# A change to a kernel

A Trainium2 kernel in raw Bass. Each change is traced through the code before it is run; then its result is given, and at the end why.

## The inputs

From the reference program:

~~~python
D_MODEL = 1024
BATCH = 1
SEQ = 256
DEPTH = 2
MEM_TOKENS = 256
GRID_W = 64
A_HEADS = 4
A_HEAD_DIM = D_MODEL // 8
A_WIDTH = A_HEADS * A_HEAD_DIM
A_CONV = 5
A_CHUNK = 128
B_HEADS = 8
B_HEAD_DIM = D_MODEL // 16
B_WIDTH = B_HEADS * B_HEAD_DIM
NA_ROWS = 8
NA_COLS = 16
C_HEADS = 8
C_HEAD_DIM = D_MODEL // 16
C_WIDTH = C_HEADS * 2 * C_HEAD_DIM
Q_BLOCK = 128
X_HEADS = 4
X_HEAD_DIM = D_MODEL // X_HEADS
FFN_HIDDEN = -(-8 * D_MODEL // (3 * 256)) * 256
ROPE_THETA = 10000.0
LN_EPS = 1e-5
DEEPNORM_ALPHA = (2 * DEPTH) ** 0.25
DEEPNORM_BETA = (8 * DEPTH) ** -0.25
N_EVEN = (DEPTH + 1) // 2
N_ODD = DEPTH // 2
EVEN_IN = 4 * A_WIDTH + 4 * A_HEADS + 3 * B_WIDTH
STATE_NEG = -1e30
CTX_LEN = 256
HEAD_DIM = 64
GROUP_W = D_MODEL // 4
N_HEADS = GROUP_W // HEAD_DIM
N_KV_HEADS = N_HEADS // 2
GQ = N_HEADS // N_KV_HEADS
KV_W = N_KV_HEADS * HEAD_DIM
IN_W = 5 * GROUP_W + 2 * (GROUP_W + 2 * KV_W)
SHORT_CONV = 3
CONF_CONV = 31
WINDOW = 128
N_EXPERTS = 16
EPS = 1e-6
def setup_inputs(seed=0):
    out = dict(first_inputs(seed))
    for name, value in second_inputs(seed + 1).items():
        if name != "x":
            out[name + "_2"] = value
    return out
def setup_inputs(seed=0):
    import zlib
    import numpy as np
    out = dict(_drawn_inputs(seed))
    spreads = {}
    factors = {'even_rpb': 8.0,
     'odd_lambda': 7.376,
     'odd_subln_g': 7.491,
     'ada_b_2': 3.68,
     'norm1_g_2': 8.0,
     'norm2_g_2': 45.183,
     'conv_b_b_2': 64.0,
     'conv_ln_g_2': 200.0,
     'conv_ln_b_2': 200.0,
     'sink_2': 8.0,
     'q_norm_g_2': 189.024,
     'k_norm_g_2': 64.0,
     'final_g_2': 200.0,
     'conv_b_w_2': 3.478}
    for name, (base, spread) in spreads.items():
        noise = np.random.default_rng([zlib.crc32(name.encode()), seed]).standard_normal(out[name].shape)
        drawn = base * np.exp(spread * noise) if base else spread * noise
        out[name] = __import__('jax').numpy.asarray(drawn.astype(out[name].dtype))
    for name, factor in factors.items():
        out[name] = (out[name] * factor).astype(out[name].dtype)
    return out
~~~

## The kernel

This version passes the check below. Parts that the changes do not touch are left out, as marked.

~~~python
import math
from contextlib import ExitStack
import numpy as np
import concourse.bass as bass
from concourse import mybir
F32 = mybir.dt.float32
F32R = mybir.dt.float32r
ALU = mybir.AluOpType
ACT = mybir.ActivationFunctionType
AX = mybir.AxisListType
P = 128
D = 1024
KC = D // P
SEQ = 256
T2 = SEQ // P
DEPTH = 2
# ... lines 17 to 30 left out
N_HEADS = 4
# ... lines 32 to 62 left out
    def block(key, mat, n0, n1, kc=KC):
# ... lines 64 to 66 left out
    def matrix(key, mat, kc=KC):
# ... lines 68 to 86 left out
    for layer in range(DEPTH):
# ... lines 88 to 107 left out
    for layer in range(DEPTH):
# ... lines 109 to 123 left out
    def mark(self, kind, key, n=1):
        self.count[kind] = self.count.get(kind, 0) + n
        assert (kind, key) not in self.seen, (kind, key)
# ... lines 127 to 129 left out
def build(nc, w, out, table, stop=None):
# ... lines 131 to 137 left out
    for key, _ in units:
# ... lines 139 to 145 left out
    with ExitStack() as ctx:
# ... lines 147 to 159 left out
        sink = sb("sink", [P, DEPTH, N_HEADS])
        x, x_r = both("x", [P, 4, D])
        xT, xT_r = both("xT", [P, KC, 2 * SEQ])
# ... lines 163 to 186 left out
        ident = con("ident")
# ... lines 188 to 203 left out
        qT = area(8192, 8, SEQ)
# ... lines 205 to 263 left out
        def ctx_hat(t):
            return xT[:, 4 * (t - 2):4 * (t - 2) + 4, 0:SEQ]
# ... lines 266 to 268 left out
        S = {k: sem(k) for k in EVENTS}
# ... lines 270 to 277 left out
        dve_step = sem("dve_step")
        act_step = sem("act_step")
        pool_step = sem("pool_step")
        def signal(kind, key, n=1):
            marks.mark(kind, key, n)
            return S[kind], n
        def after(kind, key):
            return S[kind], marks.value(kind, key)
# ... lines 286 to 292 left out
        def expert_home(layer, k):
            homes, v = first_homes(layer), ring_pos[unit_at[("experts", layer)]]
            if k < len(homes) and homes[k] != "ring":
# ... lines 296 to 299 left out
                else:
                    at = 4 * int(homes[k][2])
                    room = xT[:, at:at + 4, :].rearrange("p a b -> p (a b)").rearrange("p (c n) -> p c n", c=2)
# ... lines 303 to 315 left out
        def full(key):
            b, n = fills[key]
            return bank_full[b], n
        def freed(key):
            return bank_free[fills[key][0]], 1
        def bank_of(key):
# ... lines 322 to 328 stand in the diff
                         [b_v[:, kb, 64 * h:64 * h + 64] for kb in range(2)],
# ... lines 330 to 335 stand in the diff
        ml_units = [unit("ml", h, None, None, P ** -0.5, [a_v[:, kb, P * h:P * h + P] for kb in range(2)],
                         [(y1T[:, h, :], 0)], parts=[(x_hi[:, h], y1_lo[:, h])]) for h in range(A_HEADS)]
        diff_units = [unit("diff", h, None, None, 64 ** -0.5, [v_rows[:, kb, P * h:P * h + P] for kb in range(2)],
                           [(y1T[:, h, :], 0)]) for h in range(C_HEADS)]
        def diff_probs(u, m):
            return area(1024 * m + 512 * (u["n"] % 2), 2, SEQ)
        def block2_units(layer):
# ... lines 343 to 349 stand in the diff
                                       [[half(qk, 4 * kind + 2, kv, t)] for t in tok], HD ** -0.5,
                                       [v2[:, t // P + i, kind, 64 * kv:64 * kv + 64] for t in tok for i in range(2)],
                                       [(y_hi[64 * (h % 2):64 * (h % 2) + 64, 2 * kind + h // 2, SEQ * s:SEQ * s + SEQ], 64 * (h % 2))],
                                       keys=256 * len(tok), size=1024, bias=con("winmask").rearrange("p (t k) -> p t k", t=2)
# ... lines 354 to 360 stand in the diff
        QK_AT = dict(cq0=0, cq1=1, ck0=2, dq0=4, dq1=5, dk0=6)
        def mem_units(layer):
            return [unit(f"mem{layer}", h, [qT[:, 2 * h, :], qT[:, 2 * h + 1, :]],
                         [[kT[:, 2 * h, :], kT[:, 2 * h + 1, :]]], X_HD ** -0.5,
                         [v_rows[:, kb, X_HD * h:X_HD * h + X_HD] for kb in range(2)],
                         [(y1T[:, 2 * h, :], 0), (y1T[:, 2 * h + 1, :], 0)], parts=[(x_hi[:, c], y1_lo[:, c]) for c in (2 * h, 2 * h + 1)]) for h in range(X_HEADS)]
        @block.tensor
        def _(pe):
            def open_bank(key, b):
                fills[key] = (b, filled[b] + 1)
                if filled[b]:
                    pe.wait_ge(bank_free[b], filled[b])
                filled[b] += 1
                return bank[b]
            dense = [0]
            def dense_bank(key):
                dense[0] += 1
                return open_bank(key, dense[0] % 4)
            side = [0]
            def side_bank(key):
                side[0] += 1
                return open_bank(key, 4 + side[0] % 4)
# ... lines 383 to 389 left out
            def filled_now(key):
                b, n = fills[key]
                last_fill[0] = (bank_full[b], n)
                return bank_full[b], 1
# ... lines 394 to 413 left out
            def project_T_halves(key, src, width=512, new_bank=dense_bank):
                out_banks = [new_bank(key + ("out", j)) for j in range(width // 256)]
                last_out[key] = key + ("out", len(out_banks) - 1)
                for h in range(2):
                    u, hi, lo = split_weights(key, h)
                    for j, b in enumerate(out_banks):
# ... lines 420 to 426 left out
                        if h == 1:
                            mm.then_inc(*filled_now(key + ("out", j)))
# ... lines 429 to 433 left out
            def project_rows_halves(key, src, new_bank=dense_bank):
                out_banks = [new_bank(key + ("out", t)) for t in range(T2)]
                last_out[key] = key + ("out", T2 - 1)
                for h in range(2):
                    u, hi, lo = split_weights(key, h)
                    for t in range(T2):
# ... lines 440 to 444 left out
                        if h == 1:
                            mm.then_inc(*filled_now(key + ("out", t)))
# ... lines 447 to 451 left out
            def project_rows(key, src, kc=KC, new_bank=dense_bank, ready=None, tile_ready=None):
# ... lines 453 to 455 left out
                parts = {}
# ... lines 457 to 472 left out
                for t in range(T2):
# ... lines 474 to 479 left out
                    mm.then_inc(*filled_now(key + ("out", t)))
# ... lines 481 to 494 left out
            def second_halves(key, src=y_parts):
                parts = {}
                for t in range(T2):
                    for nb in range(2):
                        if t == 0:
                            parts[nb] = split_weights(key + (nb,), 1)
                        u, hi, lo = parts[nb]
# ... lines 502 to 512 left out
            def to_T(key, rows, tiles):
                for t in tiles:
                    for h in range(2):
                        b = dense_bank(key + (t, h))
                        for c in range(4):
                            mm = pe.transpose(b[:, P * c:P * c + P], rows(t)[:, (4 * h + c) * P:(4 * h + c + 1) * P], ident)
                        mm.then_inc(*filled_now(key + (t, h)))
# ... lines 520 to 523 left out
            def scores(u):
                parts = 1 if u["keys"] == 256 else 2
                for part in range(parts):
                    b = open_bank(("s",) + u["key"] + (part,), 4 + u["n"] % 2 if parts == 1 else (4, 2)[u["n"] % 2] + part)
                    for t in (range(2) if parts == 1 else [part]):
                        for kb in range(len(u["k"])):
                            at = 256 * (t if parts == 1 else kb)
                            nk = len(u["k"][kb])
                            for c in range(nk):
                                mm = pe.matmul(b[:, at:at + 256], u["q"][c][:, t * P:t * P + P], u["k"][kb][c],
                                               start=(c == 0), stop=(c == nk - 1))
                    mm.then_inc(bank_full[fills[("s",) + u["key"] + (part,)][0]], 1)
            def turn(u):
                pe.wait_ge(*after("probs", u["key"]))
                pr = probs_of(u)
                for part in range(u["keys"] // 256):
                    key = ("pT",) + u["key"] + (part,)
                    b = open_bank(key, (6, 1)[part])
                    for kb in range(2):
                        for t in range(2):
                            mm = pe.transpose(b[:, 256 * kb + P * t:256 * kb + P * t + P],
                                              pr[:, t, (2 * part + kb) * P:(2 * part + kb + 1) * P], ident)
                    mm.then_inc(*filled_now(key))
            def values(u):
                pe.wait_ge(*after("probsT", u["key"]))
                b = open_bank(("o",) + u["key"], 7)
                n = u["keys"] // P
                for i, (_, p0) in enumerate(u["y"]):
                    dv = 64 if u["y"][i][0].shape[0] == 64 else P
                    for kb in range(n):
# ... lines 554 to 559 stand in the diff
                for i in range(len(us) + 1):
                    if i + 2 < len(us):
                        score(us[i + 2])
                    next(beside, None)
                    if i < len(us):
                        turn(us[i])
                    if i:
                        values(us[i - 1])
                    if behind:
                        behind(i)
            pe.wait_ge(*after("ident_in", 0))
            pe.wait_ge(*after("x_in", 0))
            to_T(("xT", "in"), lambda t: x[:, t, :], range(T2))
            pe.wait_ge(*after("xT", ("in", T2 - 1, 1)))
# ... lines 574 to 590 left out
            g = open_bank(("gate_cols",), 7)
            for kind in range(2):
                for d in range(2):
                    for t in range(2):
                        at = 4 * (4 * kind + 2 * d + t)
                        mm = pe.transpose(g[:, at:at + 4], g_max[:, 2 * kind + d, t * P:t * P + P], ident[0:4, 0:4])
            mm.then_inc(bank_full[7], 1)
            def mlstm_scores(h):
                b = open_bank(("cb", h), 6)
# ... lines 600 to 605 left out
                b = open_bank(("s", "ml", h, 0), 4 + h % 2)
# ... lines 607 to 625 left out
            pe.wait_ge(*after("xT", ("mem", T2 - 1, 1)))
# ... lines 627 to 631 left out
            attend(na_units, beside=memory_halves())
            pe.wait_ge(*after("oT", ("na", B_HEADS - 1)))
# ... lines 634 to 636 left out
            def norm_T(i):
                for t in range(T2):
                    for h in range(2):
                        pe.wait_ge(*after("x_ready" if h else "x_half", (i, t)))
                        b = side_bank(("xT", i, t, h))
                        for c in range(4):
                            mm = pe.transpose(b[:, P * c:P * c + P], x[:, t, (4 * h + c) * P:(4 * h + c + 1) * P], ident)
                        mm.then_inc(*filled_now(("xT", i, t, h)))
            def ada_rows(l, g, h):
# ... lines 646 to 648 left out
                else:
                    b = open_bank(key, 5 + g) if g else dense_bank(key)
# ... lines 651 to 657 left out
                else:
                    mm.then_inc(*filled_now(key))
                for j in range(4):
                    last_reader[unit_at[key + (h, j)]] = last_fill[0] if h else (half_read, halves_read[0])
            def ada_T(l, g):
                pe.wait_ge(*after("mods_rows", (l, g)))
                b = open_bank(("modsT", l, g), 4)
                for q in range(4):
                    mm = pe.transpose(b[:, P * q:P * q + P], mods_rows[g % 2][:, P * q:P * q + P], ident)
                mm.then_inc(*filled_now(("modsT", l, g)))
            second_halves(("even_out",))
            for layer in range(DEPTH):
                if layer == 1:
                    pe.wait_ge(*after("xT", (2, T2 - 1, 1)))
                    for b in range(4):
                        project_T(("odd_in", b), x_parts)
                        for j in range(2):
                            i = 2 * b + j
                            pe.wait_ge(*after("proj", ("raw", i)))
                            r = open_bank(("rot", i), 4 + j)
                            pe.matmul(r[:, :], con("rot32"), raw.rearrange("p a b -> p (a b)"), start=True, stop=True)\
                              .then_inc(*filled_now(("rot", i)))
                    for b in (4, 5):
                        project_rows(("odd_in", b), x_parts)
# ... lines 682 to 694 stand in the diff
                        for t in range(T2):
                            for kb in range(2):
                                mm = pe.matmul(b[:, P * t:P * t + P], probsT_of(u)[:, kb, P * t:P * t + P], u["v"][kb],
                                               start=(kb == 0), stop=(kb == 1))
                        mm.then_inc(*filled_now(("o",) + u["key"]))
                    def turn_o(t):
                        for g in range(2):
                            pe.wait_ge(*after("oT", ("o_norm", g, t)))
                            b = dense_bank(("oT", g, t))
                            for h in range(4):
                                mm = pe.transpose(b[:, P * h:P * h + P], o_rows[:, t, 512 * g + P * h:512 * g + P * h + P], ident)
                            mm.then_inc(*filled_now(("oT", g, t)))
# ... lines 707 to 726 left out
                pe.wait_ge(*after("xT", (n0, T2 - 1, 1)))
# ... lines 728 to 734 left out
                def behind_head(i):
                    if i == 1:
                        ada_rows(layer, 0, 1)
                    elif i >= 3:
                        pe.wait_ge(*after("oT", (f"mem{layer}", 1)))
                        next(first)
                attend(mem_units(layer), behind=behind_head)
                pe.wait_ge(*after("oT", (f"mem{layer}", X_HEADS - 1)))
                second_halves(("mem_o", layer))
                norm_T(n0 + 1)
                pe.wait_ge(*after("xT", (n0 + 1, T2 - 1, 1)))
# ... lines 746 to 757 left out
                if layer == DEPTH - 1:
# ... lines 759 to 761 left out
                    for j in range(4):
# ... lines 763 to 767 left out
                        mm.then_inc(*filled_now(("hc", j)))
# ... lines 769 to 775 left out
            for layer in range(DEPTH):
# ... lines 777 to 779 left out
                def gate_rows_of(kind):
                    for s in range(seqs):
                        pe.wait_ge(*after("diag", (layer, kind, s)))
                        for h in range(2):
                            b = dense_bank(("gbc", layer, kind, s, h))
                            pe.matmul(b[:, :], con("ones"), (diag, diag_2)[s][:, 4 * h:4 * h + 4, :].rearrange("p a b -> p (a b)"),
                                      start=True, stop=True).then_inc(*filled_now(("gbc", layer, kind, s, h)))
                def gate_slots():
                    banks = [dense_bank(("gbc", layer, 1, h)) for h in range(2)]
                    pe.wait_ge(*after("sel", 0))
                    for s in range(seqs):
                        pe.wait_ge(*after("diag", (layer, 1, s)))
                        for h in range(2):
                            mm = pe.matmul(banks[h][:, :], sel[:, s] if seqs == 2 else con("ones"),
                                           diag_2[:, 4 * h:4 * h + 4, :].rearrange("p a b -> p (a b)"), start=(s == 0), stop=(s == seqs - 1))
                            if s == seqs - 1:
                                mm.then_inc(*filled_now(("gbc", layer, 1, h)))
# ... lines 797 to 803 left out
                if layer == 0:
# ... lines 805 to 811 left out
                    for j in range(4):
# ... lines 813 to 816 left out
                        mm.then_inc(*filled_now(("h", layer, 0, j)))
# ... lines 818 to 823 left out
                else:
                    for t in range(4):
                        pe.wait_ge(*after("xhat", (layer, 0, t)))
                    for c in range(KC):
# ... lines 828 to 830 left out
                        mm.then_inc(*filled_now(("h", layer, 0, c)))
                    pe.wait_ge(*after("hT", (layer, 0, KC - 2)))
                    pe.wait_ge(*after("hT_odd", (layer, 0, KC - 1)))
                def chunk(name, wb, at, n=n_tok):
# ... lines 835 to 837 left out
                    mm.then_inc(*filled_now(("c", layer, name)))
                def queries(name, wb, j):
# ... lines 840 to 845 left out
                    mm.then_inc(*filled_now(("c", layer, name)))
                def values2(name, wb, at):
# ... lines 848 to 852 left out
                    mm.then_inc(*filled_now(("c", layer, name)))
                def square_sums2(names):
                    for name in names:
# ... lines 856 to 858 left out
                        b = open_bank(("qss", layer, name), 4 + i)
                        pe.matmul(b[:, 0:n], con("blk64"), sq[:, i, 0:n], start=True, stop=True).then_inc(*filled_now(("qss", layer, name)))
                def rotations(names):
                    for name in names:
                        pe.wait_ge(*(after("proj", ("qk", layer, name)) if name[0] == "c" else after("rms", ("qk", layer, name))))
                        b = open_bank(("rot2", layer, name), 6 + int(name[2]))
                        pe.matmul(b[:, 0:SEQ], con("rot16"), qk[:, QK_AT[name], 0:SEQ], start=True, stop=True)\
                          .then_inc(*filled_now(("rot2", layer, name)))
                def turn_conv():
                    for c in range(2):
                        pe.wait_ge(*after("uconv", (layer, c)))
                    for tp in range(seqs):
                        b = open_bank(("u", layer, tp), 4 + tp)
                        for t in range(2):
                            for c in range(2):
                                mm = pe.transpose(b[:, 256 * t + P * c:256 * t + P * c + P],
                                                  sig[:, c, (2 * tp + t) * P:(2 * tp + t + 1) * P], ident)
                        mm.then_inc(*filled_now(("u", layer, tp)))
                for blk, n0, n1 in IN2_BLOCKS:
                    wb = wb0 if (layer, blk) == (0, "b") else w_block(("in2", layer, blk))
                    if blk in "dc":
# ... lines 880 to 888 left out
                        if blk == "d":
# ... lines 890 to 899 left out
                            mm.then_inc(*filled_now(("refold", layer)))
# ... lines 901 to 910 left out
                for c in range(2):
                    b = dense_bank(("ub", layer, c))
                    for t in tiles:
                        mm = pe.transpose(b[:, P * t:P * t + P], u_rows[:, t, P * c:P * c + P], ident)
                    mm.then_inc(*filled_now(("ub", layer, c)))
# ... lines 916 to 922 stand in the diff
                logits = open_bank(("logits", layer), 6)
                n_half = len(tiles)
                def turn_rows(k):
                    nb, t = divmod(k, n_half)
                    pe.wait_ge(*after("x2" if nb else "x2_half", (layer, 0, t) if nb else (layer, t)))
                    b = open_bank(("xr", layer, k), 4 + k % 2)
                    for c in range(4):
                        mm = pe.transpose(b[:, P * c:P * c + P], x[:, t, 512 * nb + P * c:512 * nb + P * c + P], ident)
                    mm.then_inc(*filled_now(("xr", layer, k)))
                def route(k):
# ... lines 933 to 937 left out
                    mm.then_inc(*(signal("routed", (layer, k)) if k < 2 * n_half - 1 else filled_now(("logits", layer))))
                for nb in range(2):
                    wb = w_block(("out2", layer, nb))
                    for t in tiles:
# ... lines 942 to 945 left out
                        mm.then_inc(*filled_now(("out2", layer, nb, "out", t)))
# ... lines 947 to 959 left out
                for t in range(T2):
                    mm = pe.transpose(b[0:R, P * t:P * t + P], aff[:, t].rearrange("p s e -> p (s e)")[:, 0:R], ident)
                mm.then_inc(*filled_now(("affT", layer)))
# ... lines 963 to 965 left out
                for t in range(T2):
                    mm = pe.transpose(b[:, 64 * t:64 * t + R], picked[0:R, P * t:P * t + P], ident[0:R, 0:R])
                mm.then_inc(*filled_now(("posT", layer)))
# ... lines 969 to 1101 left out
        def _(pool):
            pool.dma_start(gate_w[:, :, :], w["even_w_in"][0][:, 2048:2064].rearrange("(c p) n -> p c n", p=P))\
                .then_inc(*signal("gate_w_in", 0, 16))
            pool.dma_start(sink[:, :, :], w["sink_2"].partition_broadcast(P)).then_inc(*signal("sink_in", 0, 16))
            pool.dma_start(router[:, :, :, :].rearrange("p l c e -> p (l c) e"), w["router_w_2"].rearrange("l (c p) e -> p (l c) e", p=P))\
                .then_inc(*signal("router_in", 0, 16))
            def norm_rows_in(i):
                if i == 0:
                    pool.wait_ge(*after("oT", ("na", B_HEADS - 1)))
# ... lines 1111 to 1123 left out
            for i, u in enumerate(split_units):
# ... lines 1125 to 1145 left out
            def link(ins):
                steps[0] += 1
                ins.then_inc(pool_step, 1)
                pool.wait_ge(pool_step, steps[0])
            def gate_diag(layer, kind, seqs):
                for s in range(seqs):
# ... lines 1152 to 1154 left out
                    pool.tensor_tensor(diag_2 if kind or s else diag, ident.unsqueeze(1).to_broadcast([P, KC, P]), g, ALU.mult)\
# ... lines 1156 to 1162 left out
            for layer in range(DEPTH):
# ... lines 1164 to 1166 left out
                for j, v in enumerate((gain[:, 1], shift(layer, 1))):
# ... lines 1168 to 1178 left out
                    pool.wait_ge(*after("x2", (0, 1, 3)))
                    pool.dma_start(g_row[:, 1, :], w["final_g_2"].partition_broadcast(P)).then_inc(*signal("final_row_in", 0, 16))
                for i in range(2):
                    b, c = (y_lo[:, j, 0:SEQ * seqs].rearrange("p (s k) -> p s k", k=SEQ) for j in (i, 2 + i))
                    z = z_pad[:, i, 0:seqs]
                    at = 6 * layer + i
                    pool.wait_ge(*after("ab_in", (layer, 5)))
                    tmp = xT[:, i, 0:SEQ * seqs].rearrange("p (s k) -> p s k", k=SEQ)
                    link(pool.tensor_tensor(z[:, :, 1:1 + SEQ], z[:, :, 1:1 + SEQ], c, ALU.mult))
                    link(pool.tensor_scalar(c, z[:, :, 0:SEQ], col("conv_a", at), None, ALU.mult))
                    for j in (1, 2):
                        link(pool.tensor_scalar(tmp, z[:, :, j:j + SEQ], col("conv_a", at + 2 * j), None, ALU.mult))
                        link(pool.tensor_tensor(c, c, tmp, ALU.add))
                    link(pool.tensor_tensor(b, b, c, ALU.mult))
                pool.sem_inc(*signal("short", layer))
                pool.wait_ge(*after("oT", block2_units(layer)[-1]["key"]))
                gate_diag(layer, 1, seqs)
        @block.scalar
        def _(act):
            steps = [0]
            def link(ins):
                steps[0] += 1
                ins.then_inc(act_step, 1)
                act.wait_ge(act_step, steps[0])
# ... lines 1203 to 1239 left out
            def done(kind, key):
                act.sem_inc(*signal(kind, key))
# ... lines 1242 to 1256 left out
            def norm_T(i):
                for t in range(T2):
                    if i < 5:
                        to_T(("xT", i, t), (i, t), x_hi, t)
# ... lines 1261 to 1267 stand in the diff
                    if u["bias"] is None:
                        key = ("s",) + u["key"] + (0 if parts == 1 else t,)
                        act.wait_ge(*full(key))
                        src = bank_of(key)[:, 0:512] if parts == 2 else bank_of(key)[:, 256 * t:256 * t + 256]
                        scale = u["scale"]
                    else:
                        src, scale = pr[:, t, :], 1.0
                    link(act.activation(pr[:, t, :], src, ACT.Exp, bias=small[:, m, t:t + 1], scale=scale,
                                        accum_out=small[:, m, 2 + t:3 + t]))
                    if u["bias"] is None and (parts == 2 or t == 1):
                        act.sem_inc(*freed(key))
                if u["sink"] is not None:
                    for t in range(2):
                        link(act.activation(small[:, m, 4 + t:5 + t], u["sink"], ACT.Exp, bias=small[:, m, t:t + 1]))
# ... lines 1282 to 1292 stand in the diff
                        exps(us[i])
                    if i:
                        evac_T(us[i - 1])
                    if between and i == 2:
                        between()
                    if beside:
                        beside(i)
# ... lines 1300 to 1302 left out
            for t in range(T2):
                to_T(("xT", "in", t), ("in", t), x_hi, t)
# ... lines 1305 to 1314 left out
            act.activation(g_tmp, g_tmp, ACT.Exp, scale=-1.0).then_inc(*signal("gate_exp", 0))
# ... lines 1316 to 1331 left out
            def mlstm_exps(h):
                act.wait_ge(*after("decay", h))
                for d in range(2):
                    for t in range(2):
                        e = decay[h % 2][:, d, t, :]
                        ins = act.activation(e, e, ACT.Exp, bias=gcols[:, 0, d, t, h:h + 1])
# ... lines 1338 to 1345 left out
            evac_T(ml_units[0])
# ... lines 1347 to 1368 left out
            for layer in range(DEPTH):
                if layer == 1:
# ... lines 1371 to 1389 left out
                    def diff_exps(u):
                        act.wait_ge(*after("nmax", u["key"]))
                        for m in range(2):
                            for t in range(2):
                                key = ("s",) + u["key"] + (m,)
                                link(act.activation(diff_probs(u, m)[:, t, :], bank_of(key)[:, 256 * t:256 * t + 256], ACT.Exp,
                                                    bias=small[:, u["n"] % 2, 2 * m + t:2 * m + t + 1], scale=u["scale"],
# ... lines 1397 to 1399 left out
                    def o_squares(u):
                        h = u["n"]
                        act.wait_ge(*after("oT", ("o_rows", h)))
# ... lines 1403 to 1415 left out
                    for t in range(T2):
                        for g in range(2):
                            act.wait_ge(*full(("oT", g, t)))
                            act.activation(x_hi[:, 4 * g:4 * g + 4, P * t:P * t + P], bank_of(("oT", g, t))[:, :].rearrange("p (a b) -> p a b", a=4),
                                           ACT.Copy, scale=lam[:, 6:7]).then_inc(*signal("y_hi", (g, t)))
# ... lines 1421 to 1493 left out
            for layer in range(DEPTH):
# ... lines 1495 to 1581 left out
                for j, name in enumerate(("ab0", "ab1", "ac0", "ac1")):
# ... lines 1583 to 1593 left out
                act.wait_ge(*full(("ub", layer, 1)))
                for c in range(2):
                    key = ("ub", layer, c)
                    act.wait_ge(*full(key))
                    at = 2 * layer + c
# ... lines 1599 to 1605 stand in the diff
                        act.wait_ge(*after("x2", (layer, 0, t)))
                        act.activation(xhat[:, t, :], x[:, t, :], ACT.Square, accum_out=mv[:, t, 0:1]).then_inc(*signal("ssq_act", (layer, 1, t)))
                    key = ("xr", layer, k)
                    act.wait_ge(*full(key))
# ... lines 1610 to 1637 left out
        def _(dve):
            steps = [0]
            def link(ins):
                steps[0] += 1
                ins.then_inc(dve_step, 1)
                dve.wait_ge(dve_step, steps[0])
            def done(kind, key):
                dve.sem_inc(*signal(kind, key))
            def drop(key):
                dve.sem_inc(*freed(key))
            def ada_T(l, g):
# ... lines 1649 to 1652 left out
                bias = cols[:, at:at + 16].rearrange("p (j q) -> p j q", j=4).unsqueeze(3).to_broadcast([P, 4, 4, 2])
                dst = mods_all[:, l, 16 * g:16 * g + 16, :].rearrange("p (j q) s -> p j q s", j=4)
                link(dve.tensor_tensor(dst, src, bias, ALU.add))
                drop(key)
# ... lines 1657 to 1660 left out
            def modulation(layer):
                for kind, name in enumerate(("n1", "n2")):
# ... lines 1663 to 1667 left out
            def residual_norm(i, key):
# ... lines 1669 to 1676 left out
                for t in range(T2):
# ... lines 1678 to 1683 left out
                    for nb in range(2):
                        b = bank_of(key + (nb, "out", t))[:, :]
                        centred.append(step(dve.scalar_tensor_tensor(b, b, mv[:, t, 0:1], ln_row[:, 0, 512 * nb:512 * nb + 512],
# ... lines 1687 to 1696 left out
                    for nb in range(2):
                        drop(key + (nb, "out", t))
            def rest_T(key, event, hi, lo, t):
                for h in range(2):
# ... lines 1701 to 1704 left out
                    drop(key + (h,))
                    done("xT", event + (h,))
            def norm_T(i):
                for t in range(T2):
                    rest_T(("xT", i, t), (i, t), x_hi, x_lo, t)
# ... lines 1710 to 1716 stand in the diff
                    dve.wait_ge(*full(key))
                    ts = slice(0, 2) if parts == 1 else slice(part, part + 1)
                    src = bank_of(key)[:, :].rearrange("p (t k) -> p t k", k=u["keys"])
                    if u["bias"] is not None:
                        n = u["bias"].shape[2]
                        link(dve.scalar_tensor_tensor(pr[:, ts, 0:n], src[:, :, 0:n], u["scale"], u["bias"][:, ts, :], ALU.mult, ALU.add))
                        if n < u["keys"]:
                            link(dve.tensor_scalar(pr[:, ts, n:], src[:, :, n:], u["scale"], None, ALU.mult))
                        drop(key)
                        src = pr[:, ts, :]
                    link(dve.tensor_reduce(small[:, m, 6:8][:, ts], src, AX.X, ALU.max))
                scale = u["scale"] if u["bias"] is None else 1.0
                if u["sink"] is not None:
                    if scale != 1.0:
                        link(dve.tensor_scalar(small[:, m, 6:8], small[:, m, 6:8], scale, None, ALU.mult))
                        scale = 1.0
                    link(dve.tensor_scalar(small[:, m, 6:8], small[:, m, 6:8], u["sink"], None, ALU.max))
                link(dve.tensor_scalar(small[:, m, 0:2], small[:, m, 6:8], -scale, None, ALU.mult))
                done("nmax", u["key"])
            def normalise(u):
                m, pr = u["n"] % 2, probs_of(u)
                dve.wait_ge(*after("probs_exp", u["key"]))
                if u["sink"] is not None:
                    link(dve.tensor_tensor(small[:, m, 2:4], small[:, m, 2:4], small[:, m, 4:6], ALU.add))
                link(dve.reciprocal(small[:, m, 8:10], small[:, m, 2:4]))
                for t in range(2):
                    ins = dve.tensor_scalar(pr[:, t, :], pr[:, t, :], small[:, m, 8 + t:9 + t], None, ALU.mult)
                ins.then_inc(*signal("probs", u["key"]))
            def output(u, gate=None):
                key = ("o",) + u["key"]
                dve.wait_ge(*full(key))
                for i, (y, p0) in enumerate(u["y"]):
                    src = bank_of(key)[p0:p0 + y.shape[0], 256 * i:256 * i + 256]
# ... lines 1750 to 1752 left out
                    if u["parts"] is not None:
                        hi, lo = u["parts"][i]
                        link(dve.tensor_copy(hi, src))
                        ins = dve.tensor_tensor(lo, src, hi, ALU.subtract)
                    else:
                        ins = dve.tensor_copy(y, src)
# ... lines 1759 to 1764 stand in the diff
                for i in range(len(us) + 2):
                    if i < len(us):
                        normalise(us[i])
                    if i >= 2:
                        output(us[i - 2])
                    if i + 2 < len(us):
                        maxima(us[i + 2])
            def gates():
                dve.wait_ge(*after("gate_b_in", 0))
                dve.wait_ge(*after("xT", ("mem", T2 - 1, 1)))
                for kind, dst in ((0, g_in), (1, g_forget)):
# ... lines 1776 to 1780 left out
                    drop(("gates", kind))
# ... lines 1782 to 1804 left out
            for t in range(T2):
                rest_T(("xT", "in", t), ("in", t), x_hi, x_lo, t)
# ... lines 1807 to 1821 left out
            def decays(h):
                if h >= 2:
                    dve.wait_ge(*after("probs", ("ml", h - 2)))
# ... lines 1825 to 1831 left out
            def mixes(h):
                u = ml_units[h]
                m, pr, key = h % 2, probs_of(u), ("s", "ml", h, 0)
# ... lines 1835 to 1850 left out
                if h >= 2:
                    dve.wait_ge(*full(("pT", "ml", h - 2, 0)))
# ... lines 1853 to 1858 left out
                ins.then_inc(*signal("probs", ("ml", h)))
# ... lines 1860 to 1877 left out
            for layer in range(DEPTH):
                n0 = 3 * layer
                if layer == 1:
# ... lines 1881 to 1911 left out
                        link(dve.tensor_scalar(small[:, m, 0:4], small[:, m, 12:16], -u["scale"], None, ALU.mult))
                        done("nmax", u["key"])
                    def diff_normalise(u):
# ... lines 1915 to 1924 left out
                        ins.then_inc(*signal("probs", u["key"]))
# ... lines 1926 to 1943 left out
                    for t in range(T2):
                        for g in range(2):
                            rows = o_rows[:, t, 512 * g:512 * g + 512].rearrange("p (h d) -> p h d", h=4)
                            dve.tensor_tensor(rows, rows, o_rstd[:, t, 4 * g:4 * g + 4].unsqueeze(2).to_broadcast([P, 4, P]), ALU.mult)\
                               .then_inc(*signal("oT", ("o_norm", g, t)))
# ... lines 1949 to 2038 left out
            for layer in range(DEPTH):
# ... lines 2040 to 2075 left out
                def rotate(names):
                    for name in names:
# ... lines 2078 to 2082 left out
                        drop(key)
# ... lines 2084 to 2086 left out
                for names, others in ((("dq0", "dq1"), ("cq0", "cq1")), (("dk0",), ("ck0",))):
                    for i, name in enumerate(names):
# ... lines 2089 to 2092 left out
                        drop(key)
                        done("ssq", ("qk", layer, name))
                    for i, name in enumerate(names):
# ... lines 2096 to 2112 left out
                for tp in range(seqs):
                    key = ("u", layer, tp)
                    for t in range(2):
                        tt = 2 * tp + t
                        ins = dve.tensor_scalar(u_rows[:, tt, :], bank_of(key)[:, 256 * t:256 * t + 256], mv[:, tt, 0:1], rstd[:, tt:tt + 1],
                                                ALU.subtract, ALU.mult)
                    link(ins)
# ... lines 2120 to 2126 stand in the diff
                def root_of(t):
                    dve.tensor_scalar(mv[:, t, 1:2], mv[:, t, 0:1], 1.0 / D, EPS, ALU.mult, ALU.add).then_inc(*signal("mean_sq", (layer, t)))
                    dve.wait_ge(*after("rstd", ("n3", layer, t)))
                    link(dve.reciprocal(rstd[:, t:t + 1], std[:, t:t + 1]))
# ... lines 2131 to 2134 left out
                for k in range(2 * L):
# ... lines 2136 to 2139 left out
                    drop(key)
# ... lines 2141 to 2163 left out
                drop(key)
# ... lines 2165 to 2179 left out
                drop(key)
# ... lines 2181 to 2208 left out
                def rows_in(i):
                    for h in range(2):
                        dve.wait_ge(m["xg_full"], 2 * i + h + 1)
                        for s in range(seqs):
                            shape = [P, 4, G, CAP]
                            src = bank[6 + h][:, :].rearrange("p (c e s k) -> p c e s k", c=4, e=G, s=seqs)[:, :, :, s, :]
                            tmp, dst = (v[:, 4 * h:4 * h + 4, :].rearrange("p c (e s k) -> p c e s k", e=G, s=seqs)[:, :, :, s, :] for v in (moe_tmp, moe_x))
                            a, b = (moe_mods[:, j, 4 * h:4 * h + 4, s:s + 1].unsqueeze(3).to_broadcast(shape) for j in range(2))
                            dve.tensor_tensor(tmp, src, a, ALU.mult).then_inc(m["one2"], 1)
# ... lines 2218 to 2265 left out
        at, n = CONSTS[name]
# ... lines 2267 to 2301 left out
def layout(a):
# ... lines 2303 to 2306 left out
    parts = {
# ... lines 2308 to 2336 left out
~~~

## The check

Each version is built for the chip and then run in the instruction-level simulator with its race detector on. The run must end, and the outputs must be finite and agree with the reference within bounds. A version can fail by a data race, a semaphore race, a deadlock, NaN or inf, wrong values, a read of memory that it has not written, or a refusal by the build. The simulator fills memory that was never written with NaN and refuses most reads of bytes that still belong to an earlier tile.

## Change 1, to the kernel above

~~~diff
--- before.py
+++ after.py
@@ -322,7 +322,7 @@
             return bank[fills[key][0]]
         block = ctx.enter_context(nc.Block())
         def unit(stage, i, q, k, scale, v, y, keys=256, bias=None, sink_at=None, size=512, parts=None):
-            return dict(key=(stage, i), n=i, q=q, k=k, scale=scale, v=v, y=y, keys=keys, bias=bias, sink=sink_at, size=size, parts=parts)
+            return dict(deep=4 if size == 1024 else 2, key=(stage, i), n=i, q=q, k=k, scale=scale, v=v, y=y, keys=keys, bias=bias, sink=sink_at, size=size, parts=parts)
         def half(t, c, j, n0=0, n=SEQ):
             return t[64 * j:64 * j + 64, c, n0:n0 + n]
         na_units = [unit("na", h, [half(b_qkT, h // 2, h % 2)], [[half(b_qkT, 4 + h // 2, h % 2)]], 64 ** -0.5,
@@ -330,6 +330,9 @@
                          [(y1T[64 * (h % 2):64 * (h % 2) + 64, 4 + h // 2, :], 64 * (h % 2))],
                          bias=nab[:, :, h, :], parts=[tuple(v[64 * (h % 2):64 * (h % 2) + 64, 4 + h // 2] for v in (x_hi, y1_lo))]) for h in range(B_HEADS)]
         def probs_of(u):
+            if u["size"] == 1024 and u["n"] % 4 >= 2:
+                m = u["n"] % 4
+                return xT[:, 2 * m - 4:2 * m - 2, :].rearrange("p a b -> p (a b)")[:, 0:2 * u["keys"]].rearrange("p (a b) -> p a b", a=2)
             return area(u["n"] % 2 * u["size"], 2, u["keys"])
         def probsT_of(u):
             return area(2048 + u["n"] % 2 * u["size"], u["keys"] // P, 256)
@@ -343,7 +346,7 @@
             us = []
             for s in range(2 if layer == 0 else 1):
                 for kind in range(2):
-                    for h in range(N_HEADS):
+                    for h in (0, 3, 1, 2):
                         kv = h // 2
                         tok = [0, SEQ] if s == 0 else [SEQ]
                         us.append(unit(f"mix{layer}", len(us), [half(qk, 4 * kind + h % 2, kv, SEQ * s)],
@@ -354,7 +357,7 @@
                                        if (kind, s) == (0, 0) else None, sink_at=sink[:, layer, h:h + 1] if kind == 0 else None))
             return us
         def turned(u):
-            stage, n = u["key"][0], u["n"] - 2
+            stage, n = u["key"][0], u["n"] - u["deep"]
             wide = stage[:3] == "mix" and n < 2 * N_HEADS
             return ("pT", stage, n, 1 if wide else 0)
         CHUNKS = dict(ab0=0, ab1=128, ac0=256, ac1=384, ah0=512, ah1=640, bv0=768, bv1=896, bg0=1024, bg1=1152)
@@ -554,6 +557,52 @@
                         mm = pe.matmul(b[p0:p0 + dv, 256 * i:256 * i + 256], u["v"][kb][:, i * dv:(i + 1) * dv],
                                        probsT_of(u)[:, kb, :], start=(kb == 0), stop=(kb == n - 1))
                 mm.then_inc(bank_full[7], 1)
+            def pair_scores(a, b):
+                parts = a["keys"] // 256
+                for part in range(parts):
+                    banks = []
+                    for m, u in enumerate((a, b)):
+                        at = 2 * part if parts == 2 else 2 * (u["n"] // 2 % 2)
+                        banks.append(open_bank(("s",) + u["key"] + (part,), 2 + at + m))
+                    for t in (range(2) if parts == 1 else [part]):
+                        for kb in range(len(a["k"])):
+                            at = 256 * (t if parts == 1 else kb)
+                            for u, bk in zip((a, b), banks):
+                                mm = pe.matmul(bk[:, at:at + 256], u["q"][0][:, t * P:t * P + P], u["k"][kb][0], start=True, stop=True)
+                                if (kb == len(a["k"]) - 1) and (parts == 2 or t == 1):
+                                    mm.then_inc(*filled_now(("s",) + u["key"] + (part,)))
+            def pair_turn(a, b):
+                for m, u in enumerate((a, b)):
+                    pe.wait_ge(*after("probs", u["key"]))
+                    pr = probs_of(u)
+                    for part in range(u["keys"] // 256):
+                        key = ("pT",) + u["key"] + (part,)
+                        bk = open_bank(key, (6, 1, 0)[m + part if u["keys"] == 256 or m == 0 else 2 - 2 * part])
+                        for kb in range(2):
+                            for t in range(2):
+                                mm = pe.transpose(bk[:, 256 * kb + P * t:256 * kb + P * t + P],
+                                                  pr[:, t, (2 * part + kb) * P:(2 * part + kb + 1) * P], ident)
+                        mm.then_inc(*filled_now(key))
+            def pair_values(a, b):
+                for u in (a, b):
+                    pe.wait_ge(*after("probsT", u["key"]))
+                o = open_bank(("o",) + b["key"], 7)
+                n = a["keys"] // P
+                for kb in range(n):
+                    for u in (a, b):
+                        p0 = u["y"][0][1]
+                        mm = pe.matmul(o[p0:p0 + 64, 0:256], u["v"][kb], probsT_of(u)[:, kb, :], start=(kb == 0), stop=(kb == n - 1))
+                mm.then_inc(*filled_now(("o",) + b["key"]))
+            def attend_pairs(us):
+                pairs = list(zip(us[0::2], us[1::2]))
+                pair_scores(*pairs[0])
+                for j in range(len(pairs) + 1):
+                    if j + 1 < len(pairs):
+                        pair_scores(*pairs[j + 1])
+                    if j:
+                        pair_values(*pairs[j - 1])
+                    if j < len(pairs):
+                        pair_turn(*pairs[j])
             def attend(us, score=scores, beside=iter(()), behind=None):
                 for u in us[:2]:
                     score(u)
@@ -682,13 +731,14 @@
                     pe.wait_ge(*after("rope_out", 7))
                     pe.wait_ge(*after("proj", ("odd_in", 5, "out", 1)))
                     def diff_scores(u):
-                        for m in range(2):
-                            h = u["n"]
-                            b = open_bank(("s",) + u["key"] + (m,), (4, 2)[h % 2] + m)
-                            for t in range(2):
-                                mm = pe.matmul(b[:, 256 * t:256 * t + 256], half(qT, h, m)[:, t * P:t * P + P],
+                        h = u["n"]
+                        banks = [open_bank(("s",) + u["key"] + (m,), (4, 2)[h % 2] + m) for m in range(2)]
+                        for t in range(2):
+                            for m in range(2):
+                                mm = pe.matmul(banks[m][:, 256 * t:256 * t + 256], half(qT, h, m)[:, t * P:t * P + P],
                                                half(kT, h, m), start=True, stop=True)
-                            mm.then_inc(*filled_now(("s",) + u["key"] + (m,)))
+                                if t == 1:
+                                    mm.then_inc(*filled_now(("s",) + u["key"] + (m,)))
                     def value_rows(u):
                         pe.wait_ge(*after("probsT", u["key"]))
                         b = open_bank(("o",) + u["key"], (7, 1)[u["n"] % 2])
@@ -916,7 +966,7 @@
                 pe.wait_ge(*after("rope_out", ("qk", layer, "dk0")))
                 pe.wait_ge(*after("proj", ("v2", layer, "cv")))
                 us = block2_units(layer)
-                attend(us)
+                attend_pairs(us)
                 pe.wait_ge(*after("oT", us[-1]["key"]))
                 pe.wait_ge(*after("yb", (layer, 1)))
                 pe.wait_ge(*after("short", layer))
@@ -1261,7 +1311,7 @@
             def exps(u, scale_in=True):
                 parts = 1 if u["keys"] == 256 else 2
                 act.wait_ge(*after("nmax", u["key"]))
-                if u["n"] >= 2:
+                if u["n"] >= u["deep"]:
                     act.wait_ge(*full(turned(u)))
                 pr, m = probs_of(u), u["n"] % 2
                 for t in range(2):
@@ -1282,11 +1332,17 @@
                 done("probs_exp", u["key"])
             def evac_T(u):
                 if u["n"] >= 2:
-                    act.wait_ge(*full(("o", u["key"][0], u["n"] - 2)))
+                    act.wait_ge(*full(("o", u["key"][0], u["n"] - 2 if u["deep"] == 2 else u["n"] // 2 * 2 - 1)))
                 for part in range(u["keys"] // 256):
                     key = ("pT",) + u["key"] + (part,)
                     evac(key, probsT_of(u)[:, 2 * part:2 * part + 2, :])
                 done("probsT", u["key"])
+            def attend_pairs(us):
+                for j in range(0, len(us) + 2, 2):
+                    for u in us[j:j + 2]:
+                        exps(u)
+                    for u in us[max(j - 2, 0):j]:
+                        evac_T(u)
             def attend(us, between=None, beside=None):
                 for i in range(len(us) + 1):
                     if i < len(us):
@@ -1599,7 +1655,7 @@
                     link(act.activation(yb[:, c, 0:n_tok], bank_of(key)[:, 0:n_tok], ACT.Silu, bias=col("cln_b", at), scale=col("cln_g", at)))
                     act.sem_inc(*freed(key))
                     done("yb", (layer, c))
-                attend(block2_units(layer))
+                attend_pairs(block2_units(layer))
                 for k in range(2 * len(tiles)):
                     nb, t = divmod(k, len(tiles))
                     if nb and t < tiles[-1]:
@@ -1710,7 +1766,7 @@
             def maxima(u):
                 parts = 1 if u["keys"] == 256 else 2
                 m, pr = u["n"] % 2, probs_of(u)
-                if u["n"] >= 2:
+                if u["n"] >= u["deep"]:
                     dve.wait_ge(*full(turned(u)))
                 for part in range(parts):
                     key = ("s",) + u["key"] + (part,)
@@ -1759,6 +1815,28 @@
                 link(ins)
                 drop(key)
                 done("oT", u["key"])
+            def pair_output(a, b):
+                key = ("o",) + b["key"]
+                dve.wait_ge(*full(key))
+                for u in (a, b):
+                    y, p0 = u["y"][0]
+                    ins = dve.tensor_copy(y, bank_of(key)[p0:p0 + 64, 0:256])
+                link(ins)
+                drop(key)
+                done("oT", b["key"])
+            def attend_pairs(us):
+                pairs = list(zip(us[0::2], us[1::2]))
+                for u in pairs[0]:
+                    maxima(u)
+                for j in range(len(pairs) + 1):
+                    if j < len(pairs):
+                        for u in pairs[j]:
+                            normalise(u)
+                    if j + 1 < len(pairs):
+                        for u in pairs[j + 1]:
+                            maxima(u)
+                    if j:
+                        pair_output(*pairs[j - 1])
             def attend(us):
                 for u in us[:2]:
                     maxima(u)
@@ -2120,7 +2198,7 @@
                     drop(key)
                     done("u_norm", (layer, tp))
                 rotate(("dk0",))
-                attend(block2_units(layer))
+                attend_pairs(block2_units(layer))
                 dve.wait_ge(*after("gates_bc", (layer, 0)))
                 if seqs == 2:
                     link(dve.memset(moe_pick_g, 0.0))
~~~

### Trace

1. Hunks in order.
- `unit` gains `deep`, 4 for size 1024, else 2.
- `probs_of`: size 1024 with n%4 of 2 or 3 now lives in xT[:,0:2] or xT[:,2:4].
- `block2_units`: head order becomes 0,3,1,2.
- `turned` looks back `deep` units.
- PE gains `pair_scores` (banks 2 to 5), `pair_turn` (banks 6,1,0), `pair_values` (bank 7) and `attend_pairs`.
- `diff_scores` opens both banks, then interleaves m.
- PE, ACT and DVE call `attend_pairs`. ACT's `exps` and `evac_T` and DVE's `maxima` get new lookback waits. `pair_output` evacuates bank 7 under b's key only.

2. Are the heads still matched to their data? kv = h//2 and q is `half(qk, 4*kind + h%2, kv, ...)`. Head 0 gives chunk 0, partitions 0-63; head 3 gives chunk 1, partitions 64-127. Key half and query half share kv. y takes partition 64*(h%2): 0 and 64 for pair (0,3), 64 and 0 for pair (1,2). Sink and y are indexed by h, not n, so the permutation carries through.

3. Do the paired score matmuls collide? They are in different row tiles, which the Trainium skill's PSUM page forbids in one bank at the same time. Banks are `2 + at + m`. Wide part 0: 2 and 3; part 1: 4 and 5. Narrow pair n=8,9: 2 and 3; n=10,11: 4 and 5. Each member has its own bank, and every 256-column slice is a single start/stop group.

4. `pair_values` puts two interleaved groups in bank 7. Each has `start=(kb == 0)`. Outputs are partitions 0-63 and 64-127, different quadrants, so b's start leaves a's bits alone. Contraction spans all 128 rows, so these are column tiles, which may share a bank. The final increment is on b's matmul, and TensorE matmuls complete in program order.

5. Wide `pair_turn` banks: a part 0 in 6, a part 1 in 1, b part 0 in index 2 = bank 0, b part 1 in index 0 = bank 6. The last needs ACT to free bank 6 inside the same turn. Trip j on PE: scores(j+1), values(j-1), turn(j). ACT does exps(j+1), then evac(j). exps(j+1) needs nmax(j+1). DVE runs normalise(j), maxima(j+1), output(j-1), and scores(j+1) were issued before turn(j). ACT therefore reaches evac(a) and frees bank 6 without needing b's last transpose.

6. First trips: scores(0), scores(1). The second needs banks 2 to 5 released. Units 0 to 3 are biased, so DVE's `drop(key)` in maxima(0) releases them. For kind 1, ACT's exps(j) release them before scores(j+1), after nmax(j), which DVE gave in its trip j-1. Middle, layer 0, j=4: narrow pair 8,9 waits for banks 2,3 from wide pair 3, freed by exps of units 6,7. Last: j=len(pairs), PE does values(7), whose probsT come from ACT's final trip at j=len(us). No cycle appears.

7. Lookbacks. Unit 4 waits `turned` = ("pT",stage,0,1), a part 1 in bank 1, issued after its part 0. Unit 5 waits unit 1 part 1, the last transpose of that turn. Unit 11 looks at 7, which is wide, and unit 12 at 8, narrow, part 0. `evac_T` for n=2,3 waits ("o",1), the key opened by pair 0; probsT slots n%2 are therefore read before being overwritten. `small` has two slots: maxima(j+1) follows normalise(j), which waited for `probs_exp`. These hold.

8. `pair_output` does two copies and links the second. The vector queue is strict FIFO and the linked wait covers b's copy before drop and done. The printed `oT` waits use `us[-1]`, a b member, so that key exists. `diff_scores` uses separate banks per m and increments each at t==1.

9. The new home in xT: who else touches xT[:,0:4] while block-2 attention runs? Pool's layer loop has `tmp = xT[:, i, 0:SEQ*seqs]...` for i in 0,1, written by `link(pool.tensor_scalar(tmp, z[...], ...))` and read by `link(pool.tensor_tensor(c, c, tmp, ALU.add))`. For layer 0, seqs is 2, so this covers xT[:,0,0:512] and xT[:,1,0:512]. Unit 2's probabilities are `xT[:,0:2,:]` flattened, 2*512 = 1024 elements: exactly those bytes. In layer 1 (seqs presumably 1) tmp is the first 256 columns of each row, still inside.

10. Is Pool ordered before unit 2? Pool's gate is `pool.wait_ge(*after("ab_in", (layer, 5)))`, which starts it after a projection. Its end is `pool.sem_inc(*signal("short", layer))`. The printed wait for `short` is on PE, after `attend_pairs(us)` and after `after("oT", us[-1]["key"])`. So it comes after all probabilities are used, not before. Pool's other wait, on the last `oT`, follows the convolution, so it does not put the convolution after attention either.

11. First writer of unit 2's slot: DVE `maxima`, biased branch, `scalar_tensor_tensor(pr[:, ts, 0:n], ...)`. Its waits: n=2 is not >= `deep` 4, so no `turned` wait, only `full(("s",...))`. That semaphore comes from PE, whose printed waits before the scores are `rope_out` dk0 and `proj` v2 cv. Neither is Pool's. DVE's printed run-up is `u_norm`, `rotate(("dk0",))`, then the pairs. ACT's run-up is `yb`. Pool's `link` steps go to pool_step, waited on only by Pool in the printed code. Parts of the DVE and ACT bodies are left out, so a hidden `short` wait cannot be excluded, but no printed line orders the two.

12. Before the change the probabilities sat only in `area`, so PE's late `short` wait served only y_lo. Now Pool's 14 chained operations per layer can overlap DVE writes, ACT's Exp and PE transposes of xT[:,0:2]. Unit 3's xT[:,2:4] misses tmp; expert prefetch into xT rooms depends on unseen waits.

13. Weighing: bank choice, lookbacks and trip order close. The one fault found is xT[:,0:2], shared by Pool's tmp and unit 2 with no semaphore between them. The race detector should report it before values are compared. The forecast is a data race in layer 0's block-2 attention.

Verdict before the run: it fails with a data race (chance of passing: 22 in 100).

### Result

The version failed with a data race.

~~~text
RaceCondition: Single-core race (core 0)
WRITE(xT) without proper synchronization with prior op READ(xT) which is Pool instruction #591, but this WRITE is only synchronized with Pool instructions through #585.
Prior Instruction I-11776 :  PL TensorTensor wait:S[pool_step]>=9 out=[dt.float32@arena_set+7168:[[15488, 128], [1, 512]]] in=[dt.float32@arena_set+7168:[[15488, 128], [1, 512]], dt.float32@xT_set:[[4096, 128], [1, 512]]] op=AluOpType.add  update:S[pool_step]++1
Current Instruction I-16237 : DVE TensorScalarPtr wait:S[bank_full2]>=43 out=[dt.float32@xT_set:[[4096, 128], [1, 256]]] in=[dt.float32@bank2_set:[[512, 128], [1, 256]], 0.125, dt.float32@const_set+2688:[[3808, 128], [1, 256]]] op0=AluOpType.mult reverse0=False op1=AluOpType.add reverse1=False apply_transpose=False is_tensor_scalar_addr=False is_scalar_tensor_tensor=True is_tensor_tensor_scan=False negate_second_output=False  update:S[dve_step]++1
~~~

## Trying a fix

Steps 9 to 11 found this: Pool instruction #591 reads `tmp`, xT's first 512 elements; DVE's biased write into the same row, waiting on `bank_full2` at 43, is ordered only through #585. DVE must wait for `short` before attention; relocation would risk other, unprinted users.

~~~diff
--- before.py
+++ after.py
@@ -2199,4 +2199,5 @@
                     done("u_norm", (layer, tp))
                 rotate(("dk0",))
+                dve.wait_ge(*after("short", layer))
                 attend_pairs(block2_units(layer))
                 dve.wait_ge(*after("gates_bc", (layer, 0)))
~~~

`short` follows Pool's last linked convolution step, so DVE's writes come after every use of `tmp`; ACT and PE inherit that order through `nmax` and `probs`. The printed convolution needs nothing from this attention, so no cycle is visible. Layer 1's increment follows layer 0's on Pool, so the count is safe. The remaining risk is an unprinted user of xT[:, 0:4], such as an expert load gated before attention ends. Chance of passing: 66 in 100.

The patched version passed the check.

The pass confirms that `short` before DVE's attention ends the race; the patched version was not run on a chip. The wait cures the fault but adds more order than needed. "DVE must wait for `short` before attention" is too wide: only pair 1's `maxima` needs it, so pair 0's DVE work is held behind the convolution without need. The risks named for relocation and for an expert load were guesses at left-out lines.

## Why change 1 failed

In the earlier kernel `probs_of` returned `area(...)`, so attention probabilities never met `tmp`, and that version passed with its printed wait on `short` after attention. Once both share bytes of `xT`, Pool's last read needs a semaphore path to DVE's first write. A chip would be exposed too: the Trainium skill's architecture overview says engines run in parallel and synchronise only through semaphores, so the scores could replace `tmp` mid-convolution (not run).

The trace in hindsight. The forecast was right, and for the right cause. Steps 9 to 11 decided it. One index in step 6 slips: 4 is the number of the narrow pair 8,9, but PE issues its scores in trip j = 3, since trip j issues `scores(j+1)`; the banks and the releases named there are right, so no cycle appears. Step 12's claim that the old `short` wait "served only y_lo" is a guess, since later users of `xT` are partly left out. Step 11 left open a hidden `short` wait in DVE's omitted lines; the message settles that none ordered this pair. Step 12's doubt about expert prefetch rested on left-out lines; the patched version keeps these slots and passes the check.

To carry over. When a change moves a buffer into an existing tensor used as scratch, list every engine's accesses to those bytes and check that semaphores, directly or through other engines, order the earlier accesses before the new first write, and the new accesses before the next reuse of those bytes.
